# A change to a kernel

A Trainium2 kernel in raw Bass. Each change is traced through the code before it is run; then its result is given, and at the end why.

## The inputs

From the reference program:

~~~python
D_MODEL = 1024
BATCH = 1
SEQ = 512
DEPTH = 1
GRID_W = 64
CTX_LEN = 256
MIX_W = D_MODEL
NA_HEADS = 8
NA_HEAD_DIM = 64
NA_W = NA_HEADS * NA_HEAD_DIM
NA_KH = 8
NA_KW = 16
SGU_GROUPS = 8
SGU_W = MIX_W - NA_W
SGU_GROUP_DIM = SGU_W // SGU_GROUPS
SGU_CHUNK = 128
IN_COLS = 3 * NA_W + 2 * SGU_W
N_GROUPS = 4
EXPERTS_PER_GROUP = 4
N_EXPERTS = N_GROUPS * EXPERTS_PER_GROUP
TOP_K = 2
D_EXPERT = D_MODEL // 2
N_MOD = 6
EPS = 1e-6
DEPTH_2 = 2
D_MIX = D_MODEL
D_CONV = D_MIX // 4
D_LRU = D_MIX // 4
D_ATTN = D_MIX // 2
CONV_KERNEL = 31
LRU_HEADS = 4
LRU_HEAD_DIM = D_LRU // LRU_HEADS
LRU_CONV = 4
LRU_C = 8.0
HEAD_DIM = 64
N_Q_HEADS = D_ATTN // HEAD_DIM
N_KV_HEADS = 2
GQA_REP = N_Q_HEADS // N_KV_HEADS
KV_DIM = N_KV_HEADS * HEAD_DIM
WINDOW = 128
BLOCK = 128
REL_BUCKETS = 32
REL_MAX_DIST = 128
D_FF = 2816
ALPHA = (2.0 * DEPTH_2) ** 0.25
BETA = (8.0 * DEPTH_2) ** -0.25
LN_EPS = 1e-5
D_IN = 2 * D_CONV + 2 * D_LRU + D_ATTN + 2 * KV_DIM
def setup_inputs(seed=0):
    out = dict(first_inputs(seed))
    for name, value in second_inputs(seed + 1).items():
        if name != "x":
            out[name + "_2"] = value
    return out
def setup_inputs(seed=0):
    import zlib
    import numpy as np
    out = dict(_drawn_inputs(seed))
    spreads = {}
    factors = {'q_gain': 8.0,
     'k_gain': 8.0,
     'rpb': 8.0,
     'sgu_ln': 200.0,
     'sgu_b': 200.0,
     'out_gain': 16.587,
     'rg_b': 200.0,
     're_b': 200.0,
     'conv_dw_b_2': 8.0,
     'conv_ln_g_2': 3.138,
     'conv_ln_b_2': 8.0,
     'lru_conv_b_2': 3.857,
     'lru_ba_2': 64.0,
     'lru_bx_2': 31.638,
     'attn_sinks_2': 23.436,
     'rg_w': 2.889,
     're_w': 3.533,
     'w1': 2.746,
     'rel_bias_2': 2.782}
    for name, (base, spread) in spreads.items():
        noise = np.random.default_rng([zlib.crc32(name.encode()), seed]).standard_normal(out[name].shape)
        drawn = base * np.exp(spread * noise) if base else spread * noise
        out[name] = __import__('jax').numpy.asarray(drawn.astype(out[name].dtype))
    for name, factor in factors.items():
        out[name] = (out[name] * factor).astype(out[name].dtype)
    return out
~~~

## The kernel

This version passes the check below. Parts that the changes do not touch are left out, as marked.

~~~python
import concourse.bass as bass
from concourse import mybir
from contextlib import ExitStack
import numpy as np
import math
f32 = mybir.dt.float32
f32r = mybir.dt.float32r
ALU = mybir.AluOpType
ACT = mybir.ActivationFunctionType
AX = mybir.AxisListType
ds = bass.ds
P = 128
SEQ = 512
D = 1024
KC = D // P
TB = SEQ // P
HALF = 512
LAYERS = 2
D_FF = 2816
FC = D_FF // P
# ... lines 21 to 29 left out
CONV_K = 31
LRU_K = 4
LRU_C = 8.0
QH = 8
BAND = 2 * P
NEG = -1e30
REL_BUCKETS = 32
REL_MAX_DIST = 128
DIST = 3 * P
# ... lines 39 to 43 left out
GRID = 64
KW = 16
RP = 2 * GRID - 1
NDR = 15
WCOLS = 32
QCOLS = 16
# ... lines 50 to 53 left out
D_EXP = 512
# ... lines 55 to 59 left out
    def __init__(self, at, pairs=0):
        self.at, self.pairs, self.slot = at, pairs, at % 2
# ... lines 62 to 65 left out
class DistanceRows:
    def __init__(self, nc, room, sem, A, PS):
        self.nc, self.A, self.PS = nc, A, PS
        self.rows = nc.dram_tensor("dist_rows", [QH, P, DIST], f32, kind="Internal").ap()
        self.bucket_hot, self.relb = room[0:32, 0, 0:DIST], room[0:32, 0, DIST:DIST + QH]
        self.mask, self.by_dist = room[:, 0, HALF:HALF + DIST], room[:, 1, 0:DIST]
        self.wide = room[0:32, 1, HALF:HALF + P]
        self.loaded, self.widened, self.product, self.ready, self.stored = [sem("dist_" + n) for n in ("loaded", "widened", "product", "ready", "stored")]
# ... lines 74 to 94 left out
def shared(nc, ctx):
    S = Shared()
    sb = lambda n, shape, dt=f32: ctx.enter_context(nc.sbuf_tensor(n, shape, dt))
    sem = lambda n: ctx.enter_context(nc.semaphore(n))
    S.xtok = sb("xtok", [P, TB, D])
    S.xT_hi = sb("xT_hi", [P, KC, SEQ], f32r)
    S.xT_lo = sb("xT_lo", [P, KC, SEQ], f32r)
    S.raw = sb("w_raw", [P, 4, D])
    S.whi = sb("w_part_hi", [P, 2, D], f32r)
    S.wlo = sb("w_part_lo", [P, 2, D], f32r)
    S.ident = sb("identity", [P, P])
    S.PS = ctx.enter_context(nc.psum_tensor("PS", [P, 8, 512], f32))
    S.w_loaded = [sem("w_loaded0"), sem("w_loaded1")]
    S.w_hi, S.w_lo, S.w_used = sem("w_hi_ready"), sem("w_lo_ready"), sem("w_used")
    return S
def first_block(nc, ctx0, S, A, stop=None):
    xtok, xT_hi, xT_lo, raw, whi, wlo, ident, PS = S.xtok, S.xT_hi, S.xT_lo, S.raw, S.whi, S.wlo, S.ident, S.PS
# ... lines 112 to 114 left out
    def sem(n):
        own_sems.append(nc.alloc_semaphore(n))
        return own_sems[-1]
# ... lines 118 to 303 left out
        kc, of_ctx = i % KC, i // KC
# ... lines 305 to 316 left out
    def modulate_dve(dve, i):
# ... lines 318 to 324 left out
        nc.vector.tensor_tensor(lo, full, hi.bitcast(f32), ALU.subtract).then_inc(rd1, 1)
# ... lines 326 to 328 left out
    late = ((3, 0.0), (4, 1.0), (5, 0.0), (2, 0.0))
# ... lines 330 to 348 left out
    with nc.Block() as block:
# ... lines 350 to 389 left out
        def _(pe):
# ... lines 391 to 394 left out
            for n in range(N_WIN):
# ... lines 396 to 409 left out
                if kp == 0 and g >= 2:
                    pe.wait_ge(evac1, g - 1)
                    pe.wait_ge(s_out, 2 + min(g - 2, len(late)))
# ... lines 413 to 474 left out
        def _(dve):
# ... lines 476 to 536 left out
            def late_row(n):
                s = LATE_TURN[n]
                dve.wait_ge(s_wide, 2 + s + 1)
                dve.wait_ge(s_brow, 32 + 16 * len(late))
# ... lines 541 to 583 left out
    S.distance_rows = DistanceRows(nc, raw, sem, A, PS)
# ... lines 585 to 593 left out
    def value_rows(queue, b):
        for j in range(2):
            src = bass.AP(v_rows.tensor, (4 * j * GRID + W_FROM[b]) * HALF, [[GRID * HALF, 4], [HALF, WCOLS], [1, HALF]])
            queue.dma_start(v_win[b][:, j * HALF:(j + 1) * HALF], src).then_inc((s_vw, s_vp)[b // 2], 16)
# ... lines 598 to 600 left out
    with nc.Block() as block:
# ... lines 602 to 622 left out
        def _(sp):
# ... lines 624 to 631 left out
            sp.dma_start(ys[MIN_BLOCKS * P:, :].rearrange("(j p) d -> p j d", p=P),
                         vs[:, 0:2, :].rearrange("p a n -> p (a n)").unsqueeze(1).to_broadcast([P, MAX_BLOCKS - MIN_BLOCKS, D])).then_inc(s_zd, 16)
# ... lines 634 to 636 left out
        def _(pe):
            def scores(u):
# ... lines 639 to 647 left out
                for i in range(2):
                    b, bank = u % 2 * 2 + i, u % 2 * 2 + i
# ... lines 650 to 705 left out
        def _(act):
# ... lines 707 to 722 left out
            for u in range(PAIRS_):
# ... lines 724 to 728 left out
                nc.scalar.activation(pT[:, u % 2, 0, :, :].rearrange("p j q -> p (j q)"), PS[:, 4, :], ACT.Copy).then_inc(a_pt, 1)
# ... lines 730 to 732 left out
                if u == TB:
                    act.drain()
                    nc.scalar.activation(ssum[:, 0:TB], ssum[:, 0:TB], ACT.Sqrt, bias=eps6[:, 0:1], scale=1.0 / HALF).then_inc(sgr, 1)
        @block.vector
        def _(dve):
# ... lines 738 to 758 left out
            def finish(u):
                h = u // 2
                dve.wait_ge(a_o, u + 1)
                at = u % 2 * 2
                V.tensor_tensor(ona[:, at:at + 2, h * HD:(h + 1) * HD], PS[:, 6 + u % 2, 0:2 * P].rearrange("p (b d) -> p b d", d=P)[:, :, h % 2 * HD:(h % 2 + 1) * HD],
                                dn[:, u % 4, :].unsqueeze(2).to_broadcast([P, 2, HD]), ALU.mult).then_inc(a_oo, 1)
# ... lines 765 to 799 left out
    s_sr, tr5, hi5, rd5 = [sem("mrg_" + n) for n in ("root", "tr", "hi", "ready")]
# ... lines 801 to 808 left out
    with nc.Block() as block:
        @block.gpsimd
        def _(pool):
            nc.gpsimd.memset(sqb[:, 0:2, :], 0.0).then_inc(s_z2, 1)
            pool.wait_ge(s_z2, 1)
            pool.dma_start(xs_rows.rearrange("(j p) d -> p j d", p=P),
                           sqb[:, 0:2, :].rearrange("p a n -> p (a n)").unsqueeze(1).to_broadcast([P, MAX_BLOCKS + 1, D])).then_inc(s_xsz, 16)
# ... lines 816 to 825 left out
        def _(act):
            def turn(i):
# ... lines 828 to 833 left out
                nc.scalar.activation(xT_hi[:, kc, :], PS[:, 4 + i % 4, :], ACT.Copy, scale=out_gT[:, kc:kc + 1]).then_inc(hi5, 1)
# ... lines 835 to 843 left out
            nc.scalar.activation(ssum[:, 0:TB], ssum[:, 0:TB], ACT.Sqrt, bias=eps6[:, 0:1], scale=1.0 / HALF).then_inc(s_sr, 1)
# ... lines 845 to 855 left out
        def _(dve):
            V = nc.vector
            def turn(i):
# ... lines 859 to 864 left out
                V.tensor_tensor(xT_lo[:, kc, :], tmp[:, i % 2, :], xT_hi[:, kc, :].bitcast(f32), ALU.subtract).then_inc(rd5, 1)
# ... lines 866 to 937 left out
    slots = sb(moe, "slots", [P, 2, TB])
# ... lines 939 to 943 left out
    late = sb(moe, "late_constants", [P, 32])
# ... lines 945 to 958 left out
    xs_tok = sb(moe, "slot_tokens", [P, D])
    flat_hi, flat_lo = (t[:, :, :].rearrange("p k n -> p (k n)").rearrange("p (s n) -> p s n", n=D) for t in (xT_hi, xT_lo))
    def part(flat, more, s):
# ... lines 962 to 965 left out
    e_hi, e_lo, e_used, e_sc, e_xs, e_xt, e_xh, e_xl, e_sl, e_hd, e_tr, e_hh, e_hl, e_y, e_st, e_all = [
        sem("ex_" + n) for n in ("hi", "lo", "used", "rows_scattered", "rows_loaded", "rows_tr", "rows_hi", "rows_lo", "silu", "hid", "tr",
                                 "hT_hi", "hT_lo", "y", "store", "all_stored")]
    e_half, e_half_hi, e_half_lo = [sem("ex_first_half_" + n) for n in ("tr", "hi", "lo")]
# ... lines 970 to 980 left out
        near, last = [engine.value_load(plan[0:1, at:at + 1], min_val=EXPERTS - 2, max_val=MAX_BLOCKS) for at in (26, 25)]
# ... lines 982 to 984 left out
    def expert_lo(t):
        nc.vector.wait_ge(e_hi, t.done)
        nc.vector.tensor_tensor(e_wlo(t.slot), e_raw(t.slot), e_whi(t.slot).bitcast(f32), ALU.subtract).then_inc(e_lo, 1)
    def scatter(i):
        k, b = i // TB, i % TB
        nc.gpsimd.indirect_dma_start(out=xs_rows[:, :], out_offset=bass.IndirectOffsetOnAxis(ap=slot_i[:, k, b:b + 1], axis=0), in_=hf[:, b, :], in_offset=None).then_inc(e_sc, 16)
# ... lines 991 to 994 left out
    hf_hi, hf_lo = sb(rt, "h_ffn_hi", [P, TB, D], f32r), sb(rt, "h_ffn_lo", [P, TB, D], f32r)
    in_first = sb(rt, "first_slots_hot", [P, TB, P], f32r)
    rw = sb(rt, "router_w", [P, KC, 20])
    rbT = sb(rt, "router_b", [20, 1])
    lower = sb(rt, "before", [P, P])
    ones = sb(rt, "ones_rt", [P, P])
    first4 = sb(rt, "first4", [P, 4])
    jrow = sb(rt, "block_numbers", [P, P])
    lgT = sb(rt, "logitsT", [20, SEQ])
# ... lines 1004 to 1006 left out
    r1 = sb(rt, "r1", [P, 4, TB])
    r16 = sb(rt, "r16", [P, 8, TB, 16])
    unit16 = sb(rt, "ones_row", [P, 16])
    cnt = sb(rt, "counts", [P, 6, 16])
    jk = sb(rt, "slot_constants", [P, 2, 16])
    over = sb(rt, "over", [P, 16, 3])
# ... lines 1013 to 1020 stand in the diff
        sp.dma_start(rbT[0:4, :], A["rg_b"][0].unsqueeze(1)).then_inc(q_ld, 16)
        sp.dma_start(rbT[4:20, :], A["re_b"][0].rearrange("g e -> (g e)").unsqueeze(1)).then_inc(q_ld, 16)
        for n in range(FIRST - 2):
            load_up(sp, n, slice(0, 1), n)
        for n in range(RAW - FIRST):
            load_up(sp, FIRST + n, slice(1, 2), n)
        sp.wait_ge(q_n, TB)
# ... lines 1028 to 1030 left out
    def router_pool(pool):
# ... lines 1032 to 1034 left out
        pool.drain().then_inc(q_x, 1)
        pool.wait_ge(q_slots, 1)
        for i in range(5):
            scatter(i)
    def router_act(act):
        def expert_hi(n):
            t = At(0, n)
            act.wait_ge(e_ld[t.slot % RAW], t.loads)
            nc.scalar.activation(e_whi(t.slot), e_raw(t.slot), ACT.Copy).then_inc(e_hi, 1)
        for kc in range(0, KC, 2):
            act.wait_ge(q_tr, kc + 1)
            nc.scalar.activation(hfT[:, kc, :], PS[:, kc, :], ACT.Copy).then_inc(q_ev, 1)
        for b in range(TB):
            act.wait_ge(q_n, b + 1)
            nc.scalar.activation(hf_hi[:, b, :], hf[:, b, :], ACT.Copy).then_inc(q_hh, 1)
        act.wait_ge(q_lgT, 1)
        nc.scalar.activation(lgT[:, :], PS[0:20, 0, :], ACT.Identity, bias=rbT[:, 0:1]).then_inc(q_lgT_out, 1)
        for n in range(3):
            expert_hi(n)
        act.wait_ge(q_e1, 2)
        nc.scalar.activation(r1[:, 2, :], r1[:, 1, :], ACT.Exp).then_inc(q_e2, 1)
        nc.scalar.activation(r80[:, 5, 0:TB, :], r80[:, 4, 0:TB, :], ACT.Exp).then_inc(q_e2, 1)
        for n in range(3, PART):
            expert_hi(n)
        for h in range(2):
            act.wait_ge(q_in, h + 1)
            nc.scalar.activation(xs_tok[:, h * HALF:(h + 1) * HALF], PS[:, 6 + h, :], ACT.Copy).then_inc(q_xs, 1)
    def router_pe(pe):
        for b in range(TB):
            pe.wait_ge(q_n, b + 1)
            for kc in range(KC):
                last = nc.tensor.transpose(PS[:, kc, b * P:(b + 1) * P], hf[:, b, kc * P:(kc + 1) * P], ident[:, :])
                if b == TB - 1:
                    last.then_inc(q_tr, 1)
        pe.wait_ge(q_ld, 96)
        for kc in range(KC):
            pe.wait_ge(q_ev_v if kc % 2 else q_ev, kc // 2 + 1)
            last = nc.tensor.matmul(PS[0:20, 0, :], rw[:, kc, :], hfT[:, kc, :], start=kc == 0, stop=kc == KC - 1)
        last.then_inc(q_lgT, 1)
        pe.wait_ge(q_lgT_out, 1)
        for b in range(TB):
            last = nc.tensor.transpose(PS[:, 1, b * 20:(b + 1) * 20], lgT[:, b * P:(b + 1) * P], ident[0:20, 0:20])
        last.then_inc(q_lg, 1)
        pe.wait_ge(q_x, 1)
        pe.wait_ge(q_m, 1)
        masks = r16[:, 2, :, :].rearrange("p b n -> p (b n)")
        nc.tensor.matmul(PS[:, 4, 0:TB * 16], ones[:, :], masks, start=True, stop=True)
# ... lines 1082 to 1092 stand in the diff
        dr = dve.drain
        V.reciprocal(ssum[:, 0:TB], ssum[:, 0:TB])
        dr()
        def scaled(b):
            STT(hf[:, b, :], xtok[:, b, :], ssum[:, b:b + 1], scf_row, ALU.mult, ALU.mult)
        def shifted(b):
            TT(hf[:, b, :], hf[:, b, :], shf_row, ALU.add).then_inc(q_n, 1)
        scaled(0)
        for b in range(TB):
            dr()
# ... lines 1103 to 1105 left out
        for kc in range(1, KC, 2):
            dve.wait_ge(q_tr, kc + 1)
            V.tensor_copy(hfT[:, kc, :], PS[:, kc, :]).then_inc(q_ev_v, 1)
        dve.wait_ge(q_ld, 96)
        TS(jk[:, 0, :], jrow[:, 0:16], float(P), None, ALU.mult)
        TS(jk[:, 1, :], jrow[:, 0:16], -float(P), float(P * (EXPERTS - 1)), ALU.mult, ALU.add)
        TS(jmore[:, 0, :], jrow[:, 0:24], -float(EXPERTS), None, ALU.add)
        STT(jmore[:, 1, :], jrow[:, 0:24], float(EXPERTS), jrow[:, 0:24], ALU.is_lt, ALU.mult)
        for b in range(TB):
            dve.wait_ge(q_hh, b + 1)
            TT(hf_lo[:, b, :], hf[:, b, :], hf_hi[:, b, :].bitcast(f32), ALU.subtract)
        four = lambda a: a.unsqueeze(2).to_broadcast([P, SETS, 4])
        lg, hot_1, hot_2, work = [r80[:, k, :, :] for k in range(4)]
        top_1, top_2, gap, which = [top[:, k, :] for k in range(4)]
# ... lines 1120 to 1131 left out
        dve.wait_ge(q_lg, 1)
# ... lines 1133 to 1140 left out
        for k, hot in ((0, hot_1), (1, hot_2)):
# ... lines 1142 to 1145 left out
        dr().then_inc(q_m, 1)
        by_set = lambda t: t.rearrange("p (b s) -> p b s", b=TB)
        TT(r80[:, 5, 0:TB, :], by_set(gap)[:, :, 1:5], hot_g, ALU.mult)
        TT(r80[:, 4, 0:TB, :], of_group(lg)[:, :, 0:4], by_set(top_1)[:, :, 0:1].to_broadcast([P, TB, 4]), ALU.subtract).then_inc(q_e1, 1)
        dr()
        V.tensor_reduce(r1[:, 1, :], r80[:, 5, 0:TB, :], AX.X, ALU.add).then_inc(q_e1, 1)
        dve.wait_ge(q_rk, 1)
# ... lines 1153 to 1159 left out
        TT(cnt[:, 0, :], earlier[:, 3, :], of_block[:, 3, :], ALU.add)
        TT(r16[:, 5, :, :], PS[:, 5, 0:TB * 16].rearrange("p (b n) -> p b n", b=TB), earlier, ALU.add)
        dr()
        TT(over[:, :, :], cnt[:, 0, :].unsqueeze(2).to_broadcast([P, 16, 3]), jk[:, 0, 1:4].unsqueeze(1).to_broadcast([P, 16, 3]), ALU.is_gt)
        dr()
        V.tensor_reduce(cnt[:, 1, :], over[:, :, :], AX.X, ALU.add)
        TT(r16[:, 6, :, :], r16[:, 5, :, :], jk[:, 0, :].unsqueeze(1).to_broadcast([P, TB, 16]), ALU.add)
        dr()
        V.tensor_tensor_scan(cnt[:, 2, :], unit16[:, :], cnt[:, 1, :], 0.0, ALU.mult, ALU.add)
        dr()
        TT(cnt[:, 3, :], cnt[:, 2, :], cnt[:, 1, :], ALU.subtract)
        dr()
        STT(cnt[:, 4, :], cnt[:, 3, :], float(P), jk[:, 1, :], ALU.mult, ALU.add)
        dr()
        STT(r16[:, 7, :, :], r16[:, 5, :, :], float(P), cnt[:, 4, :].unsqueeze(1).to_broadcast([P, TB, 16]), ALU.is_ge, ALU.mult)
        dr()
        TT(r16[:, 6, :, :], r16[:, 6, :, :], r16[:, 7, :, :], ALU.add)
        dr()
        TT(r16[:, 0:2, :, :].rearrange("p k b n -> p k (b n)"), r16[:, 0:2, :, :].rearrange("p k b n -> p k (b n)"),
           r16[:, 6, :, :].rearrange("p b n -> p (b n)").unsqueeze(1).to_broadcast([P, 2, TB * 16]), ALU.mult)
        dr()
        V.tensor_reduce(slots[:, :, :].rearrange("p k b -> p (k b)"), r16[:, 0:2, :, :].rearrange("p k b n -> p (k b) n"), AX.X, ALU.add)
        dr()
        V.tensor_copy(slot_i[:, :, :], slots[:, :, :]).then_inc(q_slots, 1)
# ... lines 1184 to 1189 stand in the diff
        dr()
        STT(bjf[:, 0:24], bjf[:, 0:24], float(EXPERTS - 1), jmore[:, 1, :], ALU.min, ALU.add)
        for at, more in ((24, 0), (25, 1), (26, 2)):
            TS(bjf[:, at:at + 1], cnt[:, 2, 15:16], float(EXPERTS - more), None, ALU.add)
        dr()
        TS(bjf[:, 0:24], bjf[:, 0:24], float(EXPERTS - 1), None, ALU.min)
        dr()
        V.tensor_copy(plan[:, 0:27], bjf[:, 0:27]).then_inc(q_plan, 1)
        base, late_slot, pos = late[:, 0:1], late[:, 8:12], late[:, 12:16]
        TS(base, cnt[:, 2, 15:16], float(P), float(P * (EXPERTS - 1)), ALU.mult, ALU.add)
        TT(late_slot, slots[:, 0, :], slots[:, 1, :], ALU.max)
        dr()
        TT(pos, late_slot, base.to_broadcast([P, TB]), ALU.subtract)
        TT(late[:, 16:24].rearrange("p (k b) -> p k b", k=2), slots[:, :, :], base.unsqueeze(2).to_broadcast([P, 2, TB]), ALU.is_ge)
        for n in range(2):
            expert_lo(At(0, n))
        dve.wait_ge(q_e2, 2)
        V.tensor_reduce(r1[:, 1, :], r80[:, 5, 0:TB, :], AX.X, ALU.add)
        TS(r1[:, 3, :], r1[:, 2, :], 1.0, None, ALU.add)
        dr()
        TT(r1[:, 3, :], r1[:, 3, :], r1[:, 1, :], ALU.mult)
        dr()
# ... lines 1212 to 1217 stand in the diff
    ex = ExitStack()
    KE = D_EXP // P
    sb(ex, "line_pad_rows", [P, 48])
    yb = sb(ex, "y_buf", [P, D])
    xs_hi = sb(ex, "rows_T_hi", [P, KC, P], f32r)
    xs_lo = sb(ex, "rows_T_lo", [P, KC, P], f32r)
    sl = sb(ex, "silu_e", [P, D_EXP])
    hid = sb(ex, "hidden_e", [P, D_EXP])
# ... lines 1226 to 1228 left out
    in_lastT = sb(ex, "last_slots_hotT", [P, SEQ], f32r)
    XS, HT = (xs_hi, xs_lo), (hT_hi, hT_lo)
    l_hot, l_tr, l_hotT = sem("last_hot"), sem("last_hot_turned"), sem("last_hot_ready")
    def experts_sp(sp, first_tile):
        router_sp(sp)
        def rows(j):
            sp.dma_start(xs_tok[:, :], xs_rows[ds(j * P, P), :]).then_inc(e_xs, 16)
        for n in range(RAW - FIRST, FIRST):
            wait_lo(sp, At(0, n - RAW + FIRST))
            load_up(sp, FIRST + n, slice(1, 2), n)
# ... lines 1239 to 1250 stand in the diff
                wait_lo(sp, At(j, n, 1))
                load_up(sp, FIRST + n, ds(e, 1), n)
                if n == 3:
                    sp.wait_ge(e_xt, j)
                    rows(j)
# ... lines 1256 to 1259 left out
        sp.wait_ge(e_xt, n_blocks)
        rows(n_blocks)
# ... lines 1262 to 1270 left out
    def experts_pool(pool):
        router_pool(pool)
        for i in range(5, 2 * TB):
            scatter(i)
        G = nc.gpsimd
# ... lines 1276 to 1281 stand in the diff
        G.tensor_tensor(is_late, is_late, gates[:, :, :], ALU.mult)
        pool.drain()
        G.tensor_tensor(shift, shift, slots[:, :, :], ALU.add)
        G.tensor_tensor(g_last, is_late[:, 0, :], is_late[:, 1, :], ALU.add)
        G.tensor_tensor(gates[:, :, :], gates[:, :, :], is_late, ALU.subtract)
        pool.drain()
        G.tensor_copy(late_slot_i[:, 0:2 * TB], late[:, 24:32])
        pool.drain()
        pool.wait_ge(e_all, 1)
# ... lines 1291 to 1304 stand in the diff
            wait_lo(pe, t)
            for kk in range(2):
                kc = n % 4 * 2 + kk
                last = product(PS[:, 2 + n // 4, :], XS, (slice(None), kc), (e_whi(t.slot), e_wlo(t.slot)), (slice(None), slice(kk * D_EXP, (kk + 1) * D_EXP)), kc == 0, kc == KC - 1)
            last.then_inc(e_used, 1)
        def down(t, k):
            wait_lo(pe, t)
            for h in range(2):
                last = product(PS[:, 6 + h, :], HT, (slice(None), k), (e_whi(t.slot), e_wlo(t.slot)), (slice(None), slice(h * HALF, (h + 1) * HALF)), k == 0, k == KE - 1)
            last.then_inc(e_used, 1)
        def hidden_T(n):
            for k in range(KE):
                last = nc.tensor.transpose(PS[:, 4, k * P:(k + 1) * P], hid[:, k * P:(k + 1) * P], ident[:, :])
            last.then_inc(e_tr, 1)
        pe.wait_ge(q_plan, 1)
# ... lines 1320 to 1325 stand in the diff
            up(At(0, n))
            if n == 5:
                rows_T(2, True)
        with pe.Fori(1, n_blocks) as j:
            pe.wait_ge(e_hd, j + 1)
# ... lines 1331 to 1344 left out
        for b in range(TB):
            last = nc.tensor.transpose(PS[:, 5, b * P:(b + 1) * P], in_last[:, b, :], ident[:, :])
# ... lines 1347 to 1349 left out
        for h in range(2):
            for k in range(KE):
# ... lines 1352 to 1354 left out
                last = product(PS[:, 6 + h, :], HT, (slice(None), k), (e_whi(t.slot), e_wlo(t.slot)), (slice(None), slice(h * HALF, (h + 1) * HALF)), k == 0, k == KE - 1)
            last.then_inc(e_used, KE // 2)
    def experts_act(act):
        router_act(act)
        def send(n):
            act.wait_ge(e_y, n + 1)
            act.dma_start(ys[ds(n * P - P, P), :], yb[:, :]).then_inc(e_st, 16)
        def hi(t):
            act.wait_ge(e_ld[t.slot % RAW], t.loads)
            if not (t.first and t.n < PART):
                act.wait_ge(e_used, t.free)
            nc.scalar.activation(e_whi(t.slot), e_raw(t.slot), ACT.Copy).then_inc(e_hi, 1)
        def rows_hi(n):
            act.wait_ge(e_xt, n)
            nc.scalar.activation(xs_hi[:, :, :].rearrange("p k n -> p (k n)"), PS[:, 0:2, :].rearrange("p a n -> p (a n)"), ACT.Copy).then_inc(e_xh, 1)
        def hidden_hi(n):
            act.wait_ge(e_tr, n)
            nc.scalar.activation(hT_hi[:, :, :].rearrange("p k n -> p (k n)"), PS[:, 4, :], ACT.Copy).then_inc(e_hh, 1)
        def silu(n, t):
            act.wait_ge(e_used, t.done)
            act.wait_ge(e_hd, n)
            nc.scalar.activation(sl[:, :], PS[:, 2, :], ACT.Silu).then_inc(e_sl, 1)
        for h in range(2):
# ... lines 1378 to 1383 stand in the diff
            hi(At(0, n))
        def turn(j, first):
            hi(At(j, 0))
            hi(At(j, 1))
# ... lines 1388 to 1391 left out
            act.wait_ge(e_used, At(j, 7, 1).done)
            rows_hi(j + 1)
# ... lines 1394 to 1411 left out
        nc.scalar.activation(in_lastT[:, :], PS[:, 5, :], ACT.Copy).then_inc(l_hotT, 1)
        act.wait_ge(e_used, Near(11).done)
    def experts_dve(dve):
        router_dve(dve)
        V = nc.vector
        lo = expert_lo
        def rows_lo(n):
            dve.wait_ge(e_xh, n)
            V.tensor_tensor(xs_lo[:, :, :].rearrange("p k n -> p (k n)"), PS[:, 0:2, :].rearrange("p a n -> p (a n)"), xs_hi[:, :, :].rearrange("p k n -> p (k n)").bitcast(f32), ALU.subtract).then_inc(e_xl, 1)
        def hidden(n, t):
            dve.wait_ge(e_sl, n)
            dve.wait_ge(e_used, t.done)
            V.tensor_tensor(hid[:, :], sl[:, :], PS[:, 3, :], ALU.mult).then_inc(e_hd, 1)
        def hidden_lo(n):
            dve.wait_ge(e_hh, n)
            V.tensor_tensor(hT_lo[:, :, :].rearrange("p k n -> p (k n)"), PS[:, 4, :], hT_hi[:, :, :].rearrange("p k n -> p (k n)").bitcast(f32), ALU.subtract).then_inc(e_hl, 1)
        def rows_out(n, done):
            dve.wait_ge(e_used, done)
            dve.wait_ge(e_st, 16 * n)
            V.tensor_tensor(yb[:, :], PS[:, 6:8, :].rearrange("p a n -> p (a n)"), gf_row[:, :], ALU.mult).then_inc(e_y, 1)
        V.sem_inc(e_st, 16)
        V.sem_inc(e_y, 1)
        V.sem_inc(e_hd, 1)
        for h in range(2):
            dve.wait_ge(*((e_half_hi, 1) if h == 0 else (e_xh, 1)))
# ... lines 1437 to 1443 stand in the diff
        Near, Last, before_last = tail(dve)
        def turn(j, first):
            for n in range(5 if first else 2):
                lo(At(j, n))
# ... lines 1448 to 1461 left out
        hidden(n_blocks, Near(7))
        rows_out(before_last, Near(11).done)
        hidden_lo(n_blocks)
        lo(Last(2))
        lo(Last(3))
        return Near(11).done, [Last(2 * h + 1).done for h in range(2)]
    S.ys, S.slot_i, S.gates, S.g_last, S.gf_row = ys, late_slot_i, gates, late[:, 4:8], gf_row
    S.e_used, S.in_lastT, S.in_lastT_ready, S.last_rows = e_used, in_lastT, l_hotT, (sl, hid)
    S.experts_sp, S.experts_pool, S.experts_pe, S.experts_act, S.experts_dve = experts_sp, experts_pool, experts_pe, experts_act, experts_dve
    for memory in (ex, moe, ctx):
        memory.close()
    def finish():
        nc.clear_and_free_semaphores(own_sems)
        nc.all_engine_barrier()
    S.finish_first = finish
# ... lines 1477 to 1483 left out
CUT = SEQ // 2
# ... lines 1485 to 1492 left out
def second_block(nc, ctx, S, A, out):
    xtok, xT_hi, xT_lo, ident, PS = S.xtok, S.xT_hi, S.xT_lo, S.ident, S.PS
    whi, wlo = S.whi, S.wlo
    def sem(n):
        return ctx.enter_context(nc.semaphore(n))
    def sb(c, n, shape, dt=f32):
        return c.enter_context(nc.sbuf_tensor(n, shape, dt))
    flat = lambda t: t.rearrange("p a n -> p (a n)")
# ... lines 1501 to 1507 left out
    def split_hi(t):
# ... lines 1509 to 1511 left out
        nc.scalar.activation(t.hi, raw[t.n % 4], ACT.Copy).then_inc(w_hi, 1)
    def split_lo(t):
        nc.vector.wait_ge(w_hi, t.made)
        nc.vector.tensor_tensor(t.lo, raw[t.n % 4], t.hi.bitcast(f32), ALU.subtract).then_inc(w_lo, 1)
# ... lines 1516 to 1532 left out
    def ffn_tile(s, k, h=None, tail=None, turns=0):
# ... lines 1534 to 1536 left out
        if k < 2 * UP_HEAD:
            at = FC - 12 + 2 * (k - 2)
# ... lines 1539 to 1597 left out
    def sums(b, h):
        at = xtok[:, b, h * HALF:(h + 1) * HALF]
# ... lines 1600 to 1615 left out
    def ln_finish_dve(dve, s, half, rows_done=None):
        at = slice(2 * half, 2 * half + 2)
# ... lines 1618 to 1631 left out
    def transposes(pe, s, half):
        if s:
            pe.wait_ge(ln_done, 2 * (s - 1) + half + 1)
        else:
            pe.wait_ge(rows_in, 2 * half + 2)
        for kc in (0, 4, 1, 5, 2, 6, 3, 7):
# ... lines 1638 to 1640 left out
    def turn_act(act, s, half, kc):
# ... lines 1642 to 1646 left out
        nc.scalar.activation(xT_hi[:, kc, cols], src, ACT.Copy).then_inc(xT_hi_ready, 1)
    def turn_dve(dve, s, half, kc):
# ... lines 1649 to 1651 left out
        nc.vector.tensor_tensor(xT_lo[:, kc, cols], src, xT_hi[:, kc, cols].bitcast(f32), ALU.subtract).then_inc(xT_ready, 1)
# ... lines 1653 to 1655 left out
    rows_in, consts_set = sem("rows_added"), sem("constants_set")
# ... lines 1657 to 1665 left out
    def ffn(s):
# ... lines 1667 to 1669 left out
        with ExitStack() as c:
# ... lines 1671 to 1695 left out
            with nc.Block() as block:
# ... lines 1697 to 1707 left out
                def _(sp):
# ... lines 1709 to 1721 left out
                    if final:
                        rows = out[0].rearrange("(b p) d -> p b d", p=P)
                        for b in range(TB):
                            sp.wait_ge(rows_final, b + 1)
                            sp.dma_start(rows[:, b, :], xtok[:, b, :]).then_inc(stored, 16)
                        sp.wait_ge(stored, 16 * TB)
                @block.scalar
                def _(act):
                    def unit(w):
# ... lines 1731 to 1735 left out
                        nc.scalar.activation(h_hi[:, ds(w.i, 1), w.cols], hsum[:, w.two:w.two + 1, 0:w.width], ACT.Copy).then_inc(f["h_hi_ready"], 1)
                    if s == 0:
# ... lines 1738 to 1740 left out
                        for h in range(2):
                            act.wait_ge(last_y, h + 1)
                            nc.scalar.activation(y_hi[h], S.last_rows[h][:, :], ACT.Copy).then_inc(last_y_hi, 1)
# ... lines 1744 to 1783 left out
                def _(dve):
                    V = nc.vector
                    def unit(w):
                        dve.wait_ge(f["silu_done"], w.done)
                        dve.wait_ge(w_used, w.up)
                        V.scalar_tensor_tensor(hsum[:, w.two, 0:w.width], silu[:, w.two, 0:w.width], 0.5, PS[:, 2 * w.two + 1, 0:w.width], ALU.mult, ALU.mult).then_inc(f["sum_done"], 1)
                        dve.wait_ge(f["h_hi_ready"], w.done)
                        V.tensor_tensor(h_lo[:, ds(w.i, 1), w.cols], hsum[:, w.two:w.two + 1, 0:w.width], h_hi[:, ds(w.i, 1), w.cols].bitcast(f32), ALU.subtract).then_inc(f["h_ready"], 1)
                    def added(b):
# ... lines 1793 to 1803 stand in the diff
                    def last_rows_lo(h):
                        dve.wait_ge(last_y_hi, h + 1)
                        V.tensor_tensor(y_lo[h], S.last_rows[h][:, :], y_hi[h].bitcast(f32), ALU.subtract).then_inc(last_y_ready, 1)
                    if s == 0:
                        ring_done, half_done = S.experts_dve(dve)
                        last_rows(0)
                        dve.wait_ge(S.e_used, ring_done)
# ... lines 1811 to 1829 stand in the diff
                        split_lo(T(2))
                        split_lo(T(3))
                        ln_finish_dve(dve, s - 1, 1)
                    unit(Unit(0))
# ... lines 1834 to 1876 left out
                def _(pe):
# ... lines 1878 to 1889 left out
                    if s == 0:
# ... lines 1891 to 1897 left out
                        pe.wait_ge(S.in_lastT_ready, 1)
# ... lines 1899 to 1945 left out
    def mixer(s):
# ... lines 1947 to 1950 left out
        with ExitStack() as c:
# ... lines 1952 to 1999 left out
            with nc.Block() as block:
# ... lines 2001 to 2026 left out
                def _(pe):
                    def unit(u):
# ... lines 2029 to 2032 left out
                        if u >= 4:
                            pe.wait_ge(m["evac"], E + u - 3)
# ... lines 2035 to 2046 left out
                    pe.wait_ge(m["evac"], E + 15)
# ... lines 2048 to 2070 left out
                def _(act):
                    def evacuate(u):
# ... lines 2073 to 2093 left out
                        op.then_inc(m["evac"], 1)
# ... lines 2095 to 2113 left out
                    for u in range(12, N_MIN + 6):
# ... lines 2115 to 2124 left out
                        if u == 17:
                            act.wait_ge(m["v_turned"], l + 1)
                            nc.scalar.activation(vt[:, :, :].rearrange("p b n -> p (b n)"), PS[:, 4, :], ACT.Copy).then_inc(m["vt_out"], 1)
# ... lines 2128 to 2144 left out
                def _(dve):
# ... lines 2146 to 2158 left out
                    def gated(half):
                        at = slice(half * CUT, (half + 1) * CUT)
                        rows = glu[:, :, CONV_K - 1 + at.start:CONV_K - 1 + at.stop]
                        dve.wait_ge(m["evac"], E + 6 * half + 4)
                        V.tensor_tensor(rows, rows, sig[:, :, at], ALU.mult)
                        dve.drain()
                    def tap(k, half=None):
                        at = slice(0, SEQ) if half is None else slice(half * CUT, (half + 1) * CUT)
                        for ch in range(2):
                            rows = glu[:, ch, at.start + k:at.stop + k]
# ... lines 2169 to 2173 left out
                    def qk_lo(n):
                        w = Unit(n + 7)
                        dve.wait_ge(m["evac"], E + w.u + 1)
# ... lines 2177 to 2208 left out
                    for k in range(EARLY_TAPS, CONV_K - PE_TAPS):
# ... lines 2210 to 2224 left out
                        if 12 <= k < 12 + LRU_K:
                            tap_l = k - 12
                            if tap_l == 0:
                                dve.wait_ge(m["evac"], E + 12)
# ... lines 2229 to 2243 left out
            with nc.Block() as block:
# ... lines 2245 to 2252 left out
                def _(pe):
                    def scores(u):
                        p, at = u % 2, 2 * (u % 2)
                        if u >= 2:
                            pe.wait_ge(m["scores_read"], U + u - 1)
                        for b in range(TB):
                            k0 = P if b == 0 else 0
                            out, rows, keys = PS[:, at + b // 2, b % 2 * BAND + k0:(b % 2 + 1) * BAND], slice(b * P, (b + 1) * P), slice(b * P - P + k0, (b + 1) * P)
# ... lines 2261 to 2303 left out
                def _(act):
                    for u in range(QH + 1):
# ... lines 2306 to 2314 left out
                        if u >= 1:
# ... lines 2316 to 2318 left out
                            nc.scalar.activation(pT[:, (u - 1) % 2, 1, :, :], PS[:, 5, :].rearrange("k (b q) -> k b q", q=P), ACT.Copy).then_inc(m["pt_out1"], 1)
# ... lines 2320 to 2325 left out
                        if u == 5:
                            act.wait_ge(m["scan_out"], l + 1)
                            nc.scalar.activation(xT_hi[:, 2:4, :], xc[:, :, :], ACT.Copy).then_inc(m["y_hi"], 1)
# ... lines 2329 to 2331 left out
                def _(dve):
# ... lines 2333 to 2354 left out
                    def normalised(u):
                        dve.wait_ge(m["o_done"], U + u + 1)
                        h = u // 2 + 4 * (u % 2)
                        V.tensor_tensor(o_tok[:, :, h * HD:(h + 1) * HD], PS[:, 6 + u % 2, :].rearrange("q (b d) -> q b d", d=P)[:, :, u % 2 * HD:(u % 2 + 1) * HD],
                                        dsum[:, u % 4, :].unsqueeze(2).to_broadcast([P, TB, HD]), ALU.mult).then_inc(m["o_out"], 1)
# ... lines 2360 to 2396 left out
            with nc.Block() as block:
# ... lines 2398 to 2403 left out
                def _(act):
                    for kc in range(4):
                        act.wait_ge(m["otr_done"], l * 4 + kc + 1)
                        nc.scalar.activation(xT_hi[:, 4 + kc, :], PS[:, kc, :], ACT.Copy).then_inc(m["y_hi"], 1)
# ... lines 2408 to 2412 left out
                    nc.scalar.activation(xT_hi[:, 0:2, :], sq[:, :, :], ACT.Copy).then_inc(m["silu_out"], 1)
# ... lines 2414 to 2422 left out
                def _(dve):
                    for kc in range(4):
                        dve.wait_ge(m["y_hi"], l * 5 + kc + 2)
                        nc.vector.tensor_tensor(xT_lo[:, 4 + kc, :], PS[:, kc, :], xT_hi[:, 4 + kc, :].bitcast(f32), ALU.subtract).then_inc(m["y_ready"], 1)
# ... lines 2427 to 2433 left out
                    nc.vector.tensor_tensor(xT_lo[:, 0:2, :], sq[:, :, :], xT_hi[:, 0:2, :].bitcast(f32), ALU.subtract).then_inc(m["conv_ready"], 1)
# ... lines 2435 to 2493 left out
def constants():
    i = np.arange(P)
    at = np.arange(3 * P)
# ... lines 2497 to 2512 left out
def laid_out(inputs):
# ... lines 2514 to 2522 left out
    rows = np.full((8, NDR, RP + 1), NEG, np.float32)
    rows[:, :, GRID - KW:GRID + KW - 1] = g("rpb")[0]
    qr, qc, kr, kc = np.ogrid[0:NB_ROWS, 0:QCOLS, 0:NB_ROWS, 0:WCOLS]
    def window(b):
        start = np.clip(QCOLS * b + qc - KW // 2, 0, GRID - KW)
        col = W_FROM[b] + kc
        at = np.where((col >= start) & (col < start + KW), GRID - 1 + col - QCOLS * b - qc, RP)
# ... lines 2530 to 2540 left out
    rows = [g("conv_dw_w_2")] + [g(n)[:, None] for n in ("conv_dw_b_2", "conv_ln_g_2", "conv_ln_b_2")] + [g("lru_conv_w_2")] + [
# ... lines 2542 to 2545 left out
def build(nc, A, out):
    with ExitStack() as ctx:
        S = shared(nc, ctx)
# ... lines 2549 to 2561 left out
~~~

## The check

Each version is built for the chip and then run in the instruction-level simulator with its race detector on. The run must end, and the outputs must be finite and agree with the reference within bounds. A version can fail by a data race, a semaphore race, a deadlock, NaN or inf, wrong values, a read of memory that it has not written, or a refusal by the build. The simulator fills memory that was never written with NaN and refuses most reads of bytes that still belong to an earlier tile.

## Change 1, to the kernel above

~~~diff
--- before.py
+++ after.py
@@ -1013,8 +1013,8 @@
     jmore = sb(rt, "block_constants", [P, 2, 24])
     bj = sb(rt, "by_block", [P, 24, 16])
     bjf = sb(rt, "by_block_sum", [P, 32])
-    q_ld, q_n, q_tr, q_ev, q_ev_v, q_lgT, q_lgT_out, q_lg, q_e1, q_e2, q_m, q_rk, q_x, q_hh, q_slots, q_in, q_xs, q_plan, q_gates = [sem("rt_" + n) for n in (
-        "loaded", "norm", "tr", "evac", "evac_v", "logitsT", "logitsT_out", "logits", "exp_in", "exp_out", "mask", "rank", "ones_set", "rows_hi", "slots", "first_hot", "first_rows", "plan_set", "gates_set")]
+    q_ld, q_n, q_tr, q_ev, q_ev_v, q_lgT, q_lgT_out, q_lg, q_e1, q_e2, q_m, q_rk, q_x, q_hh, q_slots, q_in, q_xs, q_plan, q_gates, q_in2, q_xs2 = [sem("rt_" + n) for n in (
+        "loaded", "norm", "tr", "evac", "evac_v", "logitsT", "logitsT_out", "logits", "exp_in", "exp_out", "mask", "rank", "ones_set", "rows_hi", "slots", "first_hot", "first_rows", "plan_set", "gates_set", "second_hot", "second_rows")]
     def router_sp(sp):
         for d, n in ((rw[:, :, :], "router_w"), (lower[:, :], "before"), (first4[:, :], "first4"), (jrow[:, :], "jrow")):
             sp.dma_start(d, A[n]).then_inc(q_ld, 16)
@@ -1082,11 +1082,13 @@
         nc.tensor.matmul(PS[:, 5, 0:TB * 16], lower[:, :], masks, start=True, stop=True).then_inc(q_rk, 1)
         pe.wait_ge(q_hh, TB)
         pe.wait_ge(q_slots, 2)
-        for h in range(2):
+        def chosen(hot, bank, h):
             for b in range(TB):
                 for part in (hf_hi, hf_lo):
-                    last = nc.tensor.matmul(PS[:, 6 + h, :], in_first[:, b, :], part[:, b, h * HALF:(h + 1) * HALF], start=b == 0 and part is hf_hi, stop=b == TB - 1 and part is hf_lo)
-            last.then_inc(q_in, 1)
+                    last = nc.tensor.matmul(PS[:, bank + h, :], hot[:, b, :], part[:, b, h * HALF:(h + 1) * HALF], start=b == 0 and part is hf_hi, stop=b == TB - 1 and part is hf_lo)
+            return last
+        for h in range(2):
+            chosen(in_first, 6, h).then_inc(q_in, 1)
     def router_dve(dve):
         V = nc.vector
         TT, TS, STT = V.tensor_tensor, V.tensor_scalar, V.scalar_tensor_tensor
@@ -1184,6 +1186,15 @@
         TT(r1[:, 0, :], slots[:, 0, :], slots[:, 1, :], ALU.min)
         dr()
         TT(in_first[:, :, :], jrow[:, :].unsqueeze(1).to_broadcast([P, TB, P]), r1[:, 0, :].unsqueeze(2).to_broadcast([P, TB, P]), ALU.is_equal).then_inc(q_slots, 1)
+        v = late[:, 24:28]
+        TT(v, slots[:, 0, :], slots[:, 1, :], ALU.max)
+        TS(late[:, 28:32], r1[:, 0, :], float(P), None, ALU.is_lt)
+        dr()
+        TT(v, v, r1[:, 0, :], ALU.subtract)
+        dr()
+        TT(v, v, late[:, 28:32], ALU.mult)
+        dr()
+        STT(v, v, -float(P), r1[:, 0, :], ALU.add, ALU.add)
         TT(bj[:, :, :], cnt[:, 2, :].unsqueeze(1).to_broadcast([P, 24, 16]), jmore[:, 0, :].unsqueeze(2).to_broadcast([P, 24, 16]), ALU.is_le)
         dr()
         V.tensor_reduce(bjf[:, 0:24], bj[:, :, :], AX.X, ALU.add)
@@ -1212,6 +1223,8 @@
         V.reciprocal(gates[:, 0, :], r1[:, 3, :])
         dr()
         TT(gates[:, 1, :], gates[:, 0, :], r1[:, 2, :], ALU.mult).then_inc(q_gates, 1)
+        dve.wait_ge(q_in, 2)
+        TT(in_first[:, :, :], jrow[:, :].unsqueeze(1).to_broadcast([P, TB, P]), late[:, 24:28].unsqueeze(2).to_broadcast([P, TB, P]), ALU.is_equal).then_inc(q_in2, 1)
         expert_lo(At(0, 2))
         dve.wait_ge(gf_loaded, 16)
     rt.close()
@@ -1239,12 +1252,10 @@
         sp.wait_ge(q_plan, 1)
         n_blocks = sp.value_load(plan[0:1, 24:25], min_val=EXPERTS, max_val=MAX_BLOCKS)
         Near, Last, before_last = tail(sp)
-        sp.wait_ge(e_xt, 1)
-        sp.wait_ge(e_sc, 16 * 2 * TB)
-        rows(1)
         for k in range(4):
             wait_lo(sp, At(0, k + 4))
             load_down(sp, FIRST + 8 + k, slice(0, 1), k)
+        sp.wait_ge(e_sc, 16 * 2 * TB)
         with sp.Fori(2, n_blocks) as j:
             e = sp.value_load(plan[0:1, ds(j, 1)], min_val=0, max_val=EXPERTS - 1)
             for n in range(8):
@@ -1276,6 +1287,7 @@
         g_last = late[:, 4:8]
         is_late, shift = (late[:, at:at + 8].rearrange("p (k b) -> p k b", k=2) for at in (16, 24))
         pool.wait_ge(q_gates, 1)
+        pool.wait_ge(q_in2, 1)
         G.tensor_tensor(shift, r1[:, 0, :].unsqueeze(1).to_broadcast([P, 2, TB]), slots[:, :, :], ALU.subtract)
         pool.drain()
         G.tensor_tensor(shift, shift, is_late, ALU.mult)
@@ -1291,14 +1303,17 @@
     def experts_pe(pe):
         router_pe(pe)
         def rows_T(n, more):
-            if more:
-                pe.wait_ge(e_xs, 16 * n - 16)
+            rows = yb if isinstance(n, int) and n == 2 else xs_tok
+            if rows is yb:
+                pe.wait_ge(q_xs2, 2)
+            elif more:
+                pe.wait_ge(e_xs, 16 * n - 32)
             for kc in range(KC):
                 if kc == KC // 2 and not more:
                     last.then_inc(e_half, 1)
                 if kc % (KC // 2) == 0 and not more:
                     pe.wait_ge(q_xs, 2 * kc // KC + 1)
-                last = nc.tensor.transpose(PS[:, kc // 4, (kc % 4) * P:(kc % 4 + 1) * P], xs_tok[:, kc // 2 * 2 * P:(kc // 2 + 1) * 2 * P].rearrange("t (p k) -> t k p", k=2)[:, kc % 2, :], ident[:, :])
+                last = nc.tensor.transpose(PS[:, kc // 4, (kc % 4) * P:(kc % 4 + 1) * P], rows[:, kc // 2 * 2 * P:(kc // 2 + 1) * 2 * P].rearrange("t (p k) -> t k p", k=2)[:, kc % 2, :], ident[:, :])
             last.then_inc(e_xt, 1)
         def up(t):
             n = t.n
@@ -1320,6 +1335,12 @@
         n_blocks = pe.value_load(plan[0:1, 24:25], min_val=EXPERTS, max_val=MAX_BLOCKS)
         Near, Last, before_last = tail(pe)
         rows_T(1, False)
+        pe.wait_ge(q_in2, 1)
+        for h in range(2):
+            for b in range(TB):
+                for part in (hf_hi, hf_lo):
+                    last = nc.tensor.matmul(PS[:, 4 + h, :], in_first[:, b, :], part[:, b, h * HALF:(h + 1) * HALF], start=b == 0 and part is hf_hi, stop=b == TB - 1 and part is hf_lo)
+            last.then_inc(q_in2, 1)
         for n in range(FIRST):
             if n in (0, 2):
                 pe.wait_ge(*((e_half_lo, 1) if n == 0 else (e_xl, 1)))
@@ -1378,6 +1399,9 @@
             act.wait_ge(*((e_half, 1) if h == 0 else (e_xt, 1)))
             nc.scalar.activation(xs_hi[:, 4 * h:4 * h + 4, :].rearrange("p k n -> p (k n)"), PS[:, h, :], ACT.Copy).then_inc(e_xh if h else e_half_hi, 1)
         act.wait_ge(q_plan, 1)
+        for h in range(2):
+            act.wait_ge(q_in2, h + 2)
+            nc.scalar.activation(yb[:, h * HALF:(h + 1) * HALF], PS[:, 4 + h, :], ACT.Copy).then_inc(q_xs2, 1)
         n_blocks = act.value_load(plan[0:1, 24:25], min_val=EXPERTS, max_val=MAX_BLOCKS)
         Near, Last, before_last = tail(act)
         for n in range(PART, FIRST):
@@ -1437,7 +1461,7 @@
             V.tensor_tensor(xs_lo[:, 4 * h:4 * h + 4, :].rearrange("p k n -> p (k n)"), PS[:, h, :], xs_hi[:, 4 * h:4 * h + 4, :].rearrange("p k n -> p (k n)").bitcast(f32), ALU.subtract).then_inc(e_xl if h else e_half_lo, 1)
         for n in range(3, FIRST):
             lo(At(0, n))
-        dve.wait_ge(q_in, 2)
+        dve.wait_ge(q_in2, 3)
         V.tensor_tensor(in_last[:, :, :], jrow[:, :].unsqueeze(1).to_broadcast([P, TB, P]), late[:, 12:16].unsqueeze(2).to_broadcast([P, TB, P]), ALU.is_equal).then_inc(l_hot, 1)
         dve.wait_ge(q_plan, 1)
         n_blocks = dve.value_load(plan[0:1, 24:25], min_val=EXPERTS, max_val=MAX_BLOCKS)
@@ -1793,11 +1817,16 @@
                         dve.wait_ge(y_in[b], 32)
                         for k in range(2):
                             last = V.scalar_tensor_tensor(xtok[:, b, :], y_rows[2 * b + k], S.gates[:, k, b:b + 1], xtok[:, b, :], ALU.mult, ALU.add)
-                            dve.drain()
+                            if k and b < 2:
+                                last.then_inc(rows_in, 1)
+                            else:
+                                dve.drain()
                     def added_last(b):
                         dve.wait_ge(last_added, b + 1)
                         at = (2 * b) % 8
-                        V.scalar_tensor_tensor(xtok[:, b, :], flat(PS[:, at:at + 2, :]), S.g_last[:, b:b + 1], xtok[:, b, :], ALU.mult, ALU.add).then_inc(rows_in, 1)
+                        last = V.scalar_tensor_tensor(xtok[:, b, :], flat(PS[:, at:at + 2, :]), S.g_last[:, b:b + 1], xtok[:, b, :], ALU.mult, ALU.add)
+                        if b >= 2:
+                            last.then_inc(rows_in, 1)
                     def last_rows(h):
                         dve.wait_ge(S.e_used, half_done[h])
                         V.tensor_tensor(S.last_rows[h][:, :], PS[:, 6 + h, :], S.gf_row[:, h * HALF:(h + 1) * HALF], ALU.mult).then_inc(last_y, 1)
@@ -1811,19 +1840,20 @@
                         split_lo(T(0))
                         last_rows_lo(0)
                         last_rows(1)
-                        added(0)
                         last_rows_lo(1)
-                        added(1)
                         added_last(0)
                         added_last(1)
+                        dve.drain()
+                        added(0)
+                        added(1)
                         split_lo(T(1))
                         for kc in range(KC):
                             turn_dve(dve, 0, 0, kc)
                         split_lo(T(2))
                         split_lo(T(3))
                         added(2)
+                        added_last(2)
                         added(3)
-                        added_last(2)
                         added_last(3)
                     else:
                         ln_sums_dve(dve, 1)
~~~

### Trace

1. Hunks in order.
 - Two semaphores, `q_in2` and `q_xs2`, are added.
 - `router_pe` moves its loop into `chosen`, still into banks 6 and 7.
 - `router_dve` computes `v` in `late[:, 24:28]` with scratch in `late[:, 28:32]`, and later rewrites `in_first` and increments `q_in2`.
 - `experts_sp` loses `sp.wait_ge(e_xt, 1)` and `rows(1)`; its `e_sc` wait moves down.
 - Pool waits on `q_in2`.
 - `rows_T` reads `yb` for n = 2 and shifts its `e_xs` count.
 - PE adds a one-hot product into banks 4 and 5; ACT copies it to `yb`.
 - DVE's `in_last` wait becomes `q_in2` 3.
 - In the second block, `rows_in` moves to `added(b)` for b < 2, and the additions are reordered.

2. Is `v` the right slot? With min < 128, v = (max-min) + (min-128) = max-128; otherwise v = min-128. A token's two experts differ and slots 128..255 belong to expert 1 alone, so only one of its slots can lie there, and it is the minimum unless the minimum is below 128. Example: (5, 140) gives 12; (130, 700) gives 2; (5, 700) gives 572, which matches no `jrow`. Unfilled slots give zero rows, as the zeroed `xs_rows` does. The values agree.

3. Are the DVE hazards covered? `r1[:, 0, :]` is drained before use. The max and the `is_lt` write different columns; `dr()` stands between each later pair. The final `STT` is followed by many drains before `in_first` reads `v`. The operands are SBUF fp32 and immediates, legal on DVE. `late[:, 16:24]` is not touched.

4. `in_first` is overwritten after `dve.wait_ge(q_in, 2)`, so both first products have finished reading. Pool overwrites `late[:, 24:32]` through `shift`, but only after `pool.wait_ge(q_in2, 1)`, which the completed rewrite increments. Both reuses are ordered.

5. `q_in2` has two incrementing engines: DVE raises it to 1, and PE raises it to 2 and 3. PE increments only after its own `pe.wait_ge(q_in2, 1)`, so value 1 can come only from DVE. ACT waits for 2 and 3; DVE waits for 3. No wait can be met by a different increment.

6. Deadlock? DVE's `q_in` wait needs PE's first products, which need `q_hh` and `q_slots`, both earlier. PE's second products need `q_gates`-time DVE work, which needs `q_e2`, issued earlier by ACT. ACT then waits on `q_in2` before `hi(At(0, n))`, while PE's second product stands before `up(At(0, 0))` and needs none of those tiles. At n = 5 `rows_T(2, True)` waits for `q_xs2` 2, which ACT passes before those tiles. No cycle shows.

7. The removed waits. `e_xt` 1 guarded overwriting `xs_tok`; the first load is now `rows(2)` in the trip j = 2, after `sp.wait_ge(e_xt, j)`, that is 2, so `rows_T(1)` has read it. `e_sc` 128 still precedes every `rows`.
 `rows_T(3)` waits for 16*3-32 = 16, one load. The last load is `rows(n_blocks)`; loads 2..n_blocks number n_blocks-1, and `rows_T(n_blocks + 1)` waits for 16*(n_blocks-1). The counts match, as far as the loop's printed part goes.

8. PSUM banks 4 and 5. They held the rank products, which DVE read before `q_slots`, hence before `q_in2` 1. ACT reads bank 4 while PE fills bank 5: different banks. `hidden_T` rewrites bank 4 only after `e_hd`, which follows a `silu` later on ACT's queue than the copies. The Trainium skill says colliding accesses need the same bank and quadrant; none is seen here. `start` on each bank's first product clears the stale written bits.

9. `yb` later: DVE's `rows_out` writes it after an `e_used` count from `down`, which PE issues after `rows_T(2)`. That reuse is ordered.

10. Do `hf_hi` and `hf_lo` still hold their data at the second product? `rt.close()` comes before `ex` is allocated, so `ex` reuses `rt`'s bytes from its start. The old last reader was the first product; now PE reads them after `rows_T(1, False)`.
 ACT meanwhile writes `xs_hi` after `e_half` and `e_xt`, with nothing ordering it after the new read, and writes `yb[:, 0:512]` after `q_in2` 2 while h = 1 still reads.
 Offsets in `ex`: pad 192 B, `yb` to 4288, `xs_hi` to 8384, `xs_lo` to 12480, `sl` to 14528, `hid` to 16576. If `hf_hi` begins `rt`, `yb` and `xs_hi` lie on it and this races.

11. Does something precede `hf_hi` in `rt`? Lines just before its allocation are left out. `hfT`, of 16384 B, has no printed allocation; placed there it would cover `yb`, `xs_hi`, `xs_lo` and `sl`, leaving only `hid` and later tiles over `hf_hi`. `hid` follows all of block 0's `up` on PE, after the second product. `in_last` is guarded by `dve.wait_ge(q_in2, 3)`, a changed wait that fits an overlap with these bytes. `jrow` and `r1` lie later in `rt` and were already read after the close. This place stays open: the deciding lines are left out.

12. Second block. `added_last(0)` and `added_last(1)` run, then `dve.drain()`, then `added(0)` and `added(1)`, each with a drain between k = 0 and k = 1. `rows_in` reaches 1 and 2 on the finishing writes, so PE's `rows_in` wait of 2 covers rows 0 and 1 and the earlier bank reads. `added(2)` drains before `added_last(2)`; likewise for 3. `rows_in` ends at 4. Closed.

13. Weighing. Counts, values, banks and semaphores close. The riskiest access is PE's second read of `hf_hi`/`hf_lo` beside ACT's writes to `xs_hi` and `yb`; no printed line orders them, and safety rests on placement that the omitted lines decide. The changed `in_last` wait suggests that overlaps were considered. The forecast leans to a pass, with a data race as the clear alternative.

Verdict before the run: it passes the check (chance of passing: 58 in 100).

### Result

The version failed with a data race.

~~~text
RaceCondition: Single-core race (core 0)
READ(late_constants) without proper synchronization with prior op WRITE(late_constants) which is Pool instruction #66, but this READ is only synchronized with Pool instructions through #52.
Prior Instruction I-3175 :  PL TensorTensor out=[dt.float32@late_constants_set+4:[[32, 128], [1, 4]]] in=[dt.float32@late_constants_set+16:[[32, 128], [1, 4]], dt.float32@late_constants_set+20:[[32, 128], [1, 4]]] op=AluOpType.add 
Current Instruction I-4478 : DVE TensorScalarPtr wait:S[last_rows_spread]>=1 out=[dt.float32@xtok_set:[[4096, 128], [1, 1024]]] in=[dt.float32@PS_set:[[4096, 128], [1, 1024]], dt.float32@late_constants_set+4:[[32, 128], [1, 1]], dt.float32@xtok_set:[[4096, 128], [1, 1024]]] op0=AluOpType.mult reverse0=False op1=AluOpType.add reverse1=False apply_transpose=False is_tensor_scalar_addr=False is_scalar_tensor_tensor=True is_tensor_tensor_scan=False negate_second_output=False 
~~~

## Trying a fix

The message names `g_last`: `late_constants` columns 4 to 7, written by Pool instruction #66 (I-3175) as the sum of columns 16 to 19 and 20 to 23. The reader, DVE I-4478, is `added_last(0)`, which takes `S.g_last` as its scalar. DVE is synchronized with Pool only through #52. Before the change, `added(0)` came first; its `dve.wait_ge(y_in[b], 32)` likely counts gathers that Pool issues after `g_last`. The change moved `added_last(0)` and `added_last(1)` ahead of it, and their `last_added` wait brings no order after #66. Step 12 closed this place without that edge. A repair must order DVE after #66. Pool can raise `q_gates` to 2 on that write, after its own wait for 1. One DVE wait at the end of `experts_dve` serves every `added_last` and keeps the new order.

~~~diff
--- before.py
+++ after.py
@@ -1295,5 +1295,5 @@
         pool.drain()
         G.tensor_tensor(shift, shift, slots[:, :, :], ALU.add)
-        G.tensor_tensor(g_last, is_late[:, 0, :], is_late[:, 1, :], ALU.add)
+        G.tensor_tensor(g_last, is_late[:, 0, :], is_late[:, 1, :], ALU.add).then_inc(q_gates, 1)
         G.tensor_tensor(gates[:, :, :], gates[:, :, :], is_late, ALU.subtract)
         pool.drain()
@@ -1489,4 +1489,5 @@
         lo(Last(2))
         lo(Last(3))
+        dve.wait_ge(q_gates, 2)
         return Near(11).done, [Last(2 * h + 1).done for h in range(2)]
     S.ys, S.slot_i, S.gates, S.g_last, S.gf_row = ys, late_slot_i, gates, late[:, 4:8], gf_row
~~~

The increment sits on the write itself, so DVE's wait for 2 orders every later read of `g_last` after it. Pool needs only `q_gates` 1 and `q_in2` 1 there, both far earlier on DVE, so no cycle arises. A wait for `q_gates` 1 stays safe, because the second increment follows the first. `gates` is still read after `y_in`. No memory or semaphore is added. The remaining risk is a later fault in the reordered additions or left-out lines. Chance of passing: 85 in 100.

The patched version passed the check.

The run confirms that `added_last(0)` lacked an order after Pool's write, and that the added one suffices; the patched version was not run on a chip. The patch cures the fault and keeps the new order of additions. Its wait also stands before `last_rows(0)`, which needs no `g_last`. That `gates` is covered by the `y_in` wait rests on left-out gathers.

## Why change 1 failed

The Trainium skill says that engines synchronize only through semaphores, so a read of an operand that another engine wrote must be ordered after that write, by a wait of its own or through earlier waits. Before the change, the gather wait in `added(0)` likely gave this order as a by-product; the lines that issue the gathers are left out. Without it a late Pool could leave a stale `g_last` for `added_last(0)`; whether timing ever allows that on a chip is not run.

The trace in hindsight. Step 12 went wrong. It checked the reordered additions for `xtok` drains and the `rows_in` count and wrote "Closed", but did not ask who writes `S.g_last`, the other operand of `added_last`. It treated the move of `added(0)` as a move of arithmetic alone; the wait inside it moved too.

Step 4 followed Pool's writes to `late[:, 24:32]` and stopped short of columns 4 to 7, after whose write no printed Pool line signalled DVE.

Step 13's "Counts, values, banks and semaphores close" is therefore false. The suspicion of steps 10 and 11 about `hf_hi` and `hf_lo` was not what the message reported. The patched version keeps those lines unchanged and passed, so the simulator found no race there; that settles nothing about a chip. The slot arithmetic of step 2 holds on recount.

To carry over. When a change moves an instruction ahead of another on the same engine, list the waits it used to inherit and check each operand's writer again, here the small gate column as well as the large rows.
